# A change to a kernel

A Trainium2 kernel in Tile. Each change is traced through the code before it is run; then its result is given, and at the end why.

## The inputs

From the reference program:

~~~python
D_MODEL = 1024
BATCH = 1
SEQ = 512
DEPTH = 2
CTX_LEN = 256
GRID_W = 64
A_WIDTH = 512
A_GROUPS = 4
CHUNK = 128
B_HEADS = 8
B_QK_DIM = 64
B_V_DIM = 2 * B_QK_DIM
B_WIDTH = B_HEADS * B_V_DIM
QK_COLS = 2 * B_HEADS * B_QK_DIM
Q_BLOCK = 128
ROPE_THETA = 10000.0
C_WIDTH = 512
CONV_W = 3
N_BRANCH = 3
D_FF = 2816
EPS = 1e-6
A_U = 0
A_V = A_U + A_WIDTH
B_Q = A_V + A_WIDTH
B_K = B_Q + QK_COLS
B_V = B_K + QK_COLS
C_IN = B_V + B_WIDTH
GATE = C_IN + 3 * C_WIDTH
IN_COLS = GATE + N_BRANCH * D_MODEL
kernel_name = 'hybrid_sgu_diffattn_shortconv_dit'
_drawn_inputs = setup_inputs
def setup_inputs(seed: int = 0) -> dict:
    key = jax.random.key(seed)
    ks = jax.random.split(key, 32)
    D = D_MODEL
    def nrm(k, shape, scale):
        return jax.random.normal(k, shape, jnp.float32) * scale
    return {
        'x': nrm(ks[0], (BATCH, SEQ, D), 1.0),
        'c': nrm(ks[1], (BATCH, D), 1.0),
        'ctx': nrm(ks[2], (BATCH, CTX_LEN, D), 1.0),
        'c_ctx': nrm(ks[3], (D,), 1.0),
        'ada_w': nrm(ks[4], (DEPTH, D, 6 * D), 0.5 * D ** -0.5),
        'ada_b': nrm(ks[5], (DEPTH, 6 * D), 0.02),
        'norm1_g': 1.0 + nrm(ks[6], (DEPTH, D), 0.02),
        'norm2_g': 1.0 + nrm(ks[7], (DEPTH, D), 0.02),
        'w_in': nrm(ks[8], (DEPTH, D, IN_COLS), D ** -0.5),
        'sgu_ln_g': 1.0 + nrm(ks[9], (DEPTH, A_WIDTH), 0.02),
        'sgu_w': nrm(ks[10], (DEPTH, A_GROUPS, CHUNK, CHUNK), CHUNK ** -0.5),
        'sgu_b': 1.0 + nrm(ks[11], (DEPTH, A_GROUPS, CHUNK), 0.02),
        'q_norm_g': 1.0 + nrm(ks[12], (DEPTH, B_QK_DIM), 0.02),
        'k_norm_g': 1.0 + nrm(ks[13], (DEPTH, B_QK_DIM), 0.02),
        'lam_q1': nrm(ks[14], (DEPTH, B_QK_DIM), 0.1),
        'lam_k1': nrm(ks[15], (DEPTH, B_QK_DIM), 0.1),
        'lam_q2': nrm(ks[16], (DEPTH, B_QK_DIM), 0.1),
        'lam_k2': nrm(ks[17], (DEPTH, B_QK_DIM), 0.1),
        'subln_g': 1.0 + nrm(ks[18], (DEPTH, B_V_DIM), 0.02),
        'conv_w': nrm(ks[19], (DEPTH, CONV_W, C_WIDTH), CONV_W ** -0.5),
        'w_br_a': nrm(ks[20], (DEPTH, A_WIDTH, D), A_WIDTH ** -0.5),
        'w_br_b': nrm(ks[21], (DEPTH, B_WIDTH, D), B_WIDTH ** -0.5),
        'w_br_c': nrm(ks[22], (DEPTH, C_WIDTH, D), C_WIDTH ** -0.5),
        'w_out': nrm(ks[23], (DEPTH, D, D), D ** -0.5),
        'ffn_up': nrm(ks[24], (DEPTH, D, 2 * D_FF), D ** -0.5),
        'ffn_conv_w': nrm(ks[25], (DEPTH, CONV_W, 2 * D_FF), CONV_W ** -0.5),
        'ffn_conv_b': nrm(ks[26], (DEPTH, 2 * D_FF), 0.02),
        'ffn_down': nrm(ks[27], (DEPTH, D_FF, D), D_FF ** -0.5),
    }
def setup_inputs(seed=0):
    import zlib
    import numpy as np
    out = dict(_drawn_inputs(seed))
    spreads = {}
    factors = {'norm1_g': 4.613,
     'norm2_g': 17.838,
     'sgu_ln_g': 50.845,
     'sgu_b': 50.054,
     'q_norm_g': 32.15,
     'k_norm_g': 27.687,
     'lam_q1': 3.558,
     'lam_k1': 11.266,
     'lam_q2': 3.613,
     'lam_k2': 4.852,
     'subln_g': 200.0,
     'ffn_conv_b': 21.031}
    for name, (base, spread) in spreads.items():
        noise = np.random.default_rng([zlib.crc32(name.encode()), seed]).standard_normal(out[name].shape)
        drawn = base * np.exp(spread * noise) if base else spread * noise
        out[name] = __import__('jax').numpy.asarray(drawn.astype(out[name].dtype))
    for name, factor in factors.items():
        out[name] = (out[name] * factor).astype(out[name].dtype)
    return out
~~~

## The kernel

This version passes the check below. Parts that the changes do not touch are left out, as marked.

~~~python
import math
import numpy as np
import concourse.bass as bass
import concourse.tile as tile
from concourse import mybir
from concourse.masks import make_identity
F32 = mybir.dt.float32
F32R = mybir.dt.float32r
I32 = mybir.dt.int32
AF = mybir.ActivationFunctionType
ALU = mybir.AluOpType
AX = mybir.AxisListType
PSUM = bass.MemoryType.PSUM
DRAM = bass.MemoryType.DRAM
NL, NC, T, D = 512, 256, 768, 1024
NH, QD, VD = 8, 64, 128
FF = 2816
NFT = FF // 128
EPS = 1e-6
GROUPS = [(0, 8), (8, 16), (16, 22)]
C_U, C_VS, C_Q, C_K, C_V, C_C, C_G = 0, 512, 1024, 2048, 3072, 4096, 5632
PC_ADAB, PC_N1, PC_N2, PC_CW, PC_FW, PC_FB, PC_SUB, PC_LNG = 0, 48, 56, 64, 76, 208, 252, 253
PC_N = 257
RW_QG, RW_KG, RW_QS, RW_KS, RW_LAM, RW_N = 0, 64, 128, 192, 256, 512
N_HALF = 2 * (NH * 3 + 12 + 4 + 4 + 24 + 8 + 8 + 8 + 44 + 24)
N_ADA = 2 * 12 * 4
def weave(*gens):
    act = [[g, 0.0, float(tot)] for g, tot in gens]
    while act:
        act.sort(key=lambda e: e[1] / e[2])
        e = act[0]
        try:
            e[1] += next(e[0])
        except StopIteration:
            act.remove(e)
class Stream:
    def __init__(self, nc, dram, pool, rbufs, sbufs):
        self.nc, self.dram, self.pool = nc, dram, pool
        self.rbufs, self.sbufs = rbufs, sbufs
        self.keys, self.loaded, self.split = [], 0, 0
        self.raw, self.hl = {}, {}
    def load_to(self, n):
        n = min(n, N_HALF)
        while self.loaded < n:
            i = self.loaded
            t = self.pool.tile([128, 1024], F32, tag="wraw", bufs=self.rbufs, name="wraw")
            self.nc.sync.dma_start(t, self.dram[i])
            self.raw[i] = t
            self.loaded += 1
    def split_to(self, n):
        n = min(n, N_HALF)
        while self.split < n:
# ... lines 53 to 55 left out
            hi = self.pool.tile([128, 1024], F32R, tag="whi", bufs=self.sbufs, name="whi")
            lo = self.pool.tile([128, 1024], F32R, tag="wlo", bufs=self.sbufs, name="wlo")
# ... lines 58 to 60 left out
            self.split += 1
    def take(self, *key):
        i = len(self.keys)
        self.keys.append(key)
        self.split_to(i + 2)
        self.load_to(i + 2 + self.rbufs)
        return self.hl.pop(i)
class Raw:
    def __init__(self, nc, dram, pool, bufs):
        self.nc, self.dram, self.pool, self.bufs = nc, dram, pool, bufs
        self.keys, self.loaded, self.raw = [], 0, {}
    def load_to(self, n):
        while self.loaded < min(n, N_ADA):
            i = self.loaded
            t = self.pool.tile([128, 1024], F32, tag="araw", bufs=self.bufs, name="araw")
            self.nc.sync.dma_start(t, self.dram[i])
            self.raw[i] = t
            self.loaded += 1
    def take(self, *key):
        i = len(self.keys)
        self.keys.append(key)
        self.load_to(i + 1)
        return self.raw.pop(i)
class Net:
    def __init__(self, tc, d, out):
        self.tc, self.nc, self.d, self.out = tc, tc.nc, d, out
    def rsqrt(self, pool, v, n, tag):
        nc = self.nc
        y = pool.tile([128, n], F32, tag=tag + "y", bufs=1, name="rsy")
        t = pool.tile([128, n], F32, tag=tag + "t", bufs=1, name="rst")
        nv = pool.tile([128, n], F32, tag=tag + "n", bufs=1, name="rsn")
        nc.vector.tensor_scalar(y.bitcast(I32), v.bitcast(I32), 1, None, ALU.logical_shift_right)
        nc.vector.tensor_scalar(y.bitcast(I32), y.bitcast(I32), -1, 0x5F3759DF, ALU.mult, ALU.add)
        nc.vector.tensor_scalar(nv, v, -0.5, None, ALU.mult)
        for _ in range(3):
            nc.vector.tensor_tensor(t, y, y, ALU.mult)
            nc.vector.tensor_tensor(t, t, nv, ALU.mult)
            nc.vector.scalar_tensor_tensor(y, t, 1.5, y, ALU.add, ALU.mult)
        return y
    def split(self, hi, lo, x):
        self.nc.scalar.copy(hi, x)
        self.nc.vector.tensor_tensor(lo, x, hi.bitcast(F32), ALU.subtract)
    def gemm(self, w, ks, xs, segs, pss, c0=0, first=True, last=True):
        nc = self.nc
        hi, lo = w
        n = len(ks)
        for i, k in enumerate(ks):
            hh = hi[:, (c0 + k) * 128:(c0 + k + 1) * 128]
            hl = lo[:, (c0 + k) * 128:(c0 + k + 1) * 128]
            xh, xl = xs[k]
            st, sp = first and i == 0, last and i == n - 1
            for (o, m, _), ps in zip(segs, pss):
                nc.tensor.matmul(ps[:, :m], lhsT=hh, rhs=xh[:, o:o + m], start=st, stop=False)
                nc.tensor.matmul(ps[:, :m], lhsT=hh, rhs=xl[:, o:o + m], start=False, stop=False)
            for (o, m, _), ps in zip(segs, pss):
                nc.tensor.matmul(ps[:, :m], lhsT=hl, rhs=xh[:, o:o + m], start=False, stop=sp)
    def fm(self, key, ks=None, xs=None, segs=None, w=None, c0=0):
        segs = segs or self.segs
        w = w or self.ws.take(*key)
        pss = [self.mm.tile([128, 512], F32, tag="mm", name="mm") for _ in segs]
        self.gemm(w, ks or list(range(8)), xs or self.h, segs, pss, c0)
        return pss
    def ada_chunk(self, l, n):
        nc = self.nc
        ps = self.mm.tile([128, 512], F32, tag="mm", name="mm")
# ... lines 126 to 135 left out
        rows = self.small.tile([2, 512], F32, tag="adarow", bufs=1, name="adarow")
        nc.scalar.copy(rows, ps[0:2, :])
        pt = self.mm.tile([128, 512], F32, tag="mm", name="mm")
# ... lines 139 to 145 left out
    def ada_chunks(self, lst):
        for l, n in lst:
            yield from self.ada_chunk(l, n)
    def scales(self, l, which):
        nc = self.nc
        g = self.pc[l][:, (PC_N1, PC_N2)[which]:(PC_N1, PC_N2)[which] + 8]
        b0 = 24 * which
        res = []
        for s in range(2):
            a = self.small.tile([128, 8], F32, tag=f"A{s}", bufs=2, name="acol")
            nc.vector.scalar_tensor_tensor(a, self.mod[l][s][:, b0 + 8:b0 + 16], 1.0, g, ALU.add, ALU.mult)
            res.append((a, self.mod[l][s][:, b0:b0 + 8]))
        return res
    def sq_acc(self, pool, k, x, n):
        nc = self.nc
        if k == 0:
            self.acc = pool.tile([128, T], F32, tag="nacc", bufs=1, name="nacc")
            nc.scalar.activation(self.acc[:, :n], x[:, :n], AF.Square)
        else:
            s = pool.tile([128, T], F32, tag="nsq", bufs=2, name="nsq")
            nc.scalar.activation(s[:, :n], x[:, :n], AF.Square)
            nc.vector.tensor_tensor(self.acc[:, :n], self.acc[:, :n], s[:, :n], ALU.add)
    def norm(self, pool, l, which, xt, segs):
# ... lines 169 to 171 left out
        v = self.small.tile([128, 6], F32, tag="nv", bufs=1, name="nv")
        for b0 in range(0, nb, 4):
            b1 = min(nb, b0 + 4)
            ps = self.mm.tile([128, 512], F32, tag="mm", name="mm")
# ... lines 176 to 184 left out
        for b0 in range(0, nb, 4):
            b1 = min(nb, b0 + 4)
            ps = self.mm.tile([128, 512], F32, tag="mm", name="mm")
# ... lines 188 to 192 left out
        for k in range(8):
            hh = self.slots.tile([128, T], F32R, tag=f"H{2 * k}", name="hh")
            hl = self.slots.tile([128, T], F32R, tag=f"H{2 * k + 1}", name="hl")
            t = pool.tile([128, T], F32, tag="nsq", bufs=2, name="nt")
# ... lines 197 to 203 left out
            for o, m, s in segs:
                a, b = sc[s]
                nc.vector.scalar_tensor_tensor(hl[:, o:o + m], t[:, o:o + m], b[:, k:k + 1],
                                               hh[:, o:o + m].bitcast(F32), ALU.add, ALU.subtract)
            self.h.append((hh, hl))
            yield 3000
    def attn_setup(self, l, pool):
        nc = self.nc
        rl = self.slots.tile([128, T], F32, tag="B7", name="rl")
        row = rl[:, 0:RW_N]
        nc.sync.dma_start(row, self.d["rows"][l:l + 1, :].to_broadcast([128, RW_N]))
        cs = self.slots.tile([128, T], F32, tag="B0", name="cs")[:, 0:512].rearrange("p (i b c) -> p i b c", i=2, b=4)
        nc.sync.dma_start(cs, self.d["rope"])
        self.cosg = pool.tile([128, 2, 8, 64], F32, tag="cosg", name="cosg")
        self.sing = pool.tile([128, 2, 8, 64], F32, tag="sing", name="sing")
        self.gqk = pool.tile([128, 2, 64], F32, tag="gqk", name="gqk")
        nc.vector.tensor_scalar(row[:, RW_QG:RW_QG + 64], row[:, RW_QG:RW_QG + 64], -0.125, None, ALU.mult)
        nc.vector.tensor_scalar(row[:, RW_QS:RW_QS + 64], row[:, RW_QS:RW_QS + 64], -0.125, None, ALU.mult)
        nc.vector.tensor_copy(self.gqk, row[:, 0:128].rearrange("p (q c) -> p q c", q=2))
        for i, (tab, r0) in enumerate(((self.cosg, RW_QG), (self.sing, RW_QS))):
            for q in range(2):
                for a in range(2):
                    nc.gpsimd.tensor_tensor(
                        tab[:, q].rearrange("p (b a) c -> p b a c", a=2)[:, :, a, :], cs[:, i],
                        row[:, r0 + 64 * q:r0 + 64 * q + 64].unsqueeze(1).to_broadcast([128, 4, 64]), ALU.mult)
        lt = rl[:, 512:640].rearrange("p (i c) -> p i c", i=2)
        lam = row[:, RW_LAM:RW_LAM + 256].rearrange("p (i s c) -> p i s c", i=2, s=2)
        nc.vector.tensor_tensor(lt, lam[:, :, 0, :], lam[:, :, 1, :], ALU.mult)
        ls = pool.tile([128, 2], F32, tag="ls", name="ls")
        nc.vector.tensor_reduce(ls, lt, AX.X, ALU.add)
        nc.scalar.activation(ls, ls, AF.Exp)
        self.neglam = self.small.tile([128, 1], F32, tag="neglam", bufs=2, name="neglam")
        lam_init = 0.8 - 0.6 * math.exp(-0.3 * l)
        nc.vector.tensor_scalar(self.neglam, ls[:, 1:2], ls[:, 0:1], -lam_init, ALU.subtract, ALU.add)
    def proj(self, l, h, pool, st):
        nc = self.nc
        wa = self.ws.take("qk", l, h, 0)
        wb = self.ws.take("qk", l, h, 1)
        zs = pool.tile([128, 2, 6, 128], F32, tag="zs", bufs=1, name="zs")
        ss = pool.tile([128, 3, 8], F32, tag="ss", bufs=1, name="ss")
        for b in range(6):
            ps = self.mm.tile([128, 512], F32, tag="mm", name="mm")
            for k in range(8):
# ... lines 247 to 249 left out
                sl = slice(b * 128, b * 128 + 128)
                nc.tensor.matmul(ps[:, :256], lhsT=hh[:, sl], rhs=hi[:, c:c + 256], start=(k == 0), stop=False)
                nc.tensor.matmul(ps[:, :256], lhsT=hh[:, sl], rhs=lo[:, c:c + 256], start=False, stop=False)
                nc.tensor.matmul(ps[:, :256], lhsT=hl[:, sl], rhs=hi[:, c:c + 256], start=False, stop=(k == 7))
                if k == 3:
                    yield 1300
            nc.scalar.copy(zs[:, :, b, :], ps[:, :256].rearrange("p (q c) -> p q c", q=2))
            if b % 2:
                c = b // 2
                sq = pool.tile([128, 2, 256], F32, tag="rt", bufs=2, name="sq")
                nc.scalar.activation(sq, zs[:, :, 2 * c:2 * c + 2, :].rearrange("p q b c -> p q (b c)"), AF.Square)
                nc.vector.tensor_reduce(ss[:, c, :], sq.rearrange("p q (s c) -> p (q s) c", c=64), AX.X, ALU.add)
            yield 1300
        ssf = ss.rearrange("p c s -> p (c s)")
        nc.vector.tensor_scalar(ssf, ssf, 1.0 / QD, EPS, ALU.mult, ALU.add)
        r = self.rsqrt(pool, ssf, 24, "qk")
        w = self.ws.take("v", l, h)
        zv = self.slots.tile([128, T], F32, tag="B0", name="zv")
        for o, m, _ in ((0, 512, 0), (512, 256, 1)):
            ps = self.mm.tile([128, 512], F32, tag="mm", name="mm")
            for q in range(4):
                self.gemm(w, [2 * q, 2 * q + 1], self.h, ((o, m, 0),), (ps,), first=(q == 0), last=(q == 3))
                if q < 3:
                    yield 2.6 * m
            nc.scalar.copy(zv[:, o:o + m], ps[:, :m])
            yield 2.6 * m
        vh = pool.tile([128, 6, 128], F32R, tag="vh", bufs=2, name="vh")
        vl = pool.tile([128, 6, 128], F32R, tag="vl", bufs=2, name="vl")
        qT = pool.tile([128, 2, 2, T], F32R, tag="qT", bufs=1, name="qT")
        kT = [self.slots.tile([128, T], F32R, tag=f"B{1 + a}", name="kT") for a in range(2)]
        for c in range(3):
            zn = zs[:, :, 2 * c:2 * c + 2, :].rearrange("p q b (a e) -> p q (b a) e", a=2)
            rr = r[:, 8 * c:8 * c + 8].rearrange("p (q s) -> p q s", q=2)
            nc.vector.tensor_tensor(zn, zn, rr.unsqueeze(3).to_broadcast([128, 2, 4, 64]), ALU.mult)
            y = pool.tile([128, 2, 4, 64], F32, tag="ry", bufs=1, name="ry")
            if c < 2:
                t2 = pool.tile([128, 2, 4, 64], F32, tag="rt", bufs=2, name="rt")
                cg, sg = self.cosg[:, :, 4 * c:4 * c + 4, :], self.sing[:, :, 4 * c:4 * c + 4, :]
                nc.vector.tensor_tensor(t2[:, :, :, 0:32], zn[:, :, :, 32:64], sg[:, :, :, 0:32], ALU.mult)
                nc.vector.tensor_tensor(t2[:, :, :, 32:64], zn[:, :, :, 0:32], sg[:, :, :, 32:64], ALU.mult)
                nc.vector.tensor_tensor(y, zn, cg, ALU.mult)
                nc.gpsimd.tensor_tensor(y, y, t2, ALU.add)
            else:
                nc.vector.tensor_tensor(y, zn, self.gqk.unsqueeze(2).to_broadcast([128, 2, 4, 64]), ALU.mult)
            qk = pool.tile([128, 2, 4, 192], F32R, tag="qks", bufs=1, name="qks")
            nc.scalar.copy(qk[:, 0].rearrange("p s (v e) -> p s v e", v=3)[:, :, 0::2, :],
                           y[:, 0].unsqueeze(2).to_broadcast([128, 4, 2, 64]))
            nc.scalar.copy(qk[:, 1, :, 0:64], y[:, 1])
            nc.vector.tensor_tensor(qk[:, :, :, 64:128], y, qk[:, :, :, 0:64].bitcast(F32), ALU.subtract)
            yield 100
            t0 = c * 256
            for v in range(3):
                if v < 2 and c == 2 and l == 1:
                    continue
                pt = self.tp.tile([128, 512], F32, tag="T", name="T")
                for a in range(2):
                    for b in range(2):
                        src = qk[:, 0, 2 * b + a, 64 * v:64 * v + 128] if v < 2 else qk[:, 1, 2 * b + a, 0:128]
                        nc.tensor.transpose(pt[:, (2 * a + b) * 128:(2 * a + b + 1) * 128], src.bitcast(F32), self.ident)
                if v < 2:
                    nc.scalar.copy(qT[:, v, :, t0:t0 + 256], pt.rearrange("p (a t) -> p a t", a=2))
                else:
                    for a in range(2):
                        nc.scalar.copy(kT[a][:, t0:t0 + 256], pt[:, 256 * a:256 * a + 256])
            yield 800
        for b0, nb in ((0, 4), (4, 2)):
            pt = self.tp.tile([128, 512], F32, tag="T", name="T")
            for b in range(nb):
                nc.tensor.transpose(pt[:, b * 128:(b + 1) * 128], zv[:, (b0 + b) * 128:(b0 + b + 1) * 128], self.ident)
            pv = pt[:, :nb * 128].rearrange("p (b e) -> p b e", b=nb)
            nc.scalar.copy(vh[:, b0:b0 + nb, :], pv)
            nc.vector.tensor_tensor(vl[:, b0:b0 + nb, :], pv, vh[:, b0:b0 + nb, :].bitcast(F32), ALU.subtract)
        st["q"], st["k"], st["vh"], st["vl"] = qT, kT, vh, vl
        yield 500
    def scores(self, st, t0, k0, nk):
        nc = self.nc
        mn = self.small.tile([128, 2], F32, tag="mn", bufs=2, name="mn")
        sm = self.small.tile([128, 2], F32, tag="sm", bufs=2, name="sm")
        p = []
        for a in range(2):
            s = self.sp.tile([128, 1024], F32, tag="S", name="S")
            for v in range(2):
                for o in range(0, nk, 512):
                    m = min(512, nk - o)
                    nc.tensor.matmul(s[:, o:o + m], lhsT=st["q"][:, v, a, t0:t0 + 128],
                                     rhs=st["k"][a][:, k0 + o:k0 + o + m], start=(v == 0), stop=(v == 1))
            nc.vector.tensor_reduce(mn[:, a:a + 1], s[:, :nk], AX.X, ALU.min)
            pa = self.slots.tile([128, T], F32, tag=f"B{3 + a + 2 * (st['n'] % 2)}", name="pa")
            nc.scalar.activation(pa[:, :nk], s[:, :nk], AF.Exp, bias=mn[:, a:a + 1], scale=-1.0,
                                 accum_out=sm[:, a:a + 1])
            p.append(pa)
        st["n"] += 1
        rc = self.small.tile([128, 2], F32, tag="rc", bufs=2, name="rc")
        nc.vector.reciprocal(rc, sm)
        c1 = self.small.tile([128, 1], F32, tag="c1", bufs=2, name="c1")
        nc.vector.tensor_tensor(c1, rc[:, 1:2], self.neglam, ALU.mult)
        nc.gpsimd.tensor_scalar(p[0][:, :nk], p[0][:, :nk], rc[:, 0:1], None, ALU.mult)
        nc.vector.scalar_tensor_tensor(p[1][:, :nk], p[1][:, :nk], c1, p[0][:, :nk], ALU.mult, ALU.add)
        return p[1]
    def to_at(self, st, a, nk, j, pool):
        nc = self.nc
        if j == 0:
            st["ah"] = pool.tile([128, 6, 256], F32R, tag="ah", bufs=1, name="ah")
            st["al"] = pool.tile([128, 6, 256], F32R, tag="al", bufs=1, name="al")
        for b0 in range(0, nk // 128, 4):
            nb = min(4, nk // 128 - b0)
            pt = self.tp.tile([128, 512], F32, tag="T", name="T")
# ... lines 357 to 363 left out
    def av(self, st, kt0, nkt, yb, t0):
        nc = self.nc
        po = self.tp.tile([128, 512], F32, tag="T", name="T")
        for i in range(nkt):
            vh, vl = st["vh"][:, kt0 + i, :], st["vl"][:, kt0 + i, :]
            nc.tensor.matmul(po[:, :256], lhsT=vh, rhs=st["ah"][:, i, :], start=(i == 0), stop=False)
            nc.tensor.matmul(po[:, :256], lhsT=vh, rhs=st["al"][:, i, :], start=False, stop=False)
            nc.tensor.matmul(po[:, :256], lhsT=vl, rhs=st["ah"][:, i, :], start=False, stop=(i == nkt - 1))
        nc.scalar.copy(yb[:, t0:t0 + 256], po[:, :256])
    def attn(self, l, h, pool, st):
        yb = self.slots.tile([128, T], F32, tag=f"A{h}", name="yb")
        self.yb[h] = yb
        st["n"] = 0
        todo = []
        seq = [(0, 0, T), (128, 0, T), (256, 0, T), (384, 0, T)]
        if l == 0:
            seq += [(512, 512, NC), (640, 512, NC)]
        def fin(i, a):
            t0, k0, nk = seq[i]
            self.to_at(st, a, nk, i % 2, pool)
            if i % 2:
                return True
            return False
        pend = None
        for i, (t0, k0, nk) in enumerate(seq):
            a = self.scores(st, t0, k0, nk)
            yield 3.4 * nk / 768 * 512
            if pend is not None:
                pi, pa = pend
                if fin(pi, pa):
                    yield 500
                    tt, kk, nn = seq[pi]
                    self.av(st, kk // 128, nn // 128, yb, tt - 128)
                    yield 2000 * nn / 768
                else:
                    yield 500
            pend = (i, a)
        pi, pa = pend
        fin(pi, pa)
        yield 500
        tt, kk, nn = seq[pi]
        self.av(st, kk // 128, nn // 128, yb, tt - 128)
        yield 2000
    def subln(self, l, pool):
        nc = self.nc
        segs = self.segs
        nb = sum(s[1] for s in segs) // 128
        n = nb * 128
        v = pool.tile([128, 8 * nb], F32, tag="sv", name="sv")
        for h in range(8):
            s = self.slots.tile([128, T], F32, tag="B7", name="ssq")
            nc.scalar.activation(s[:, :n], self.yb[h][:, :n], AF.Square)
            for b0 in range(0, nb, 4):
                b1 = min(nb, b0 + 4)
                ps = self.mm.tile([128, 512], F32, tag="mm", name="mm")
                for b in range(b0, b1):
                    nc.tensor.matmul(ps[:, (b - b0) * 128:(b - b0 + 1) * 128], lhsT=s[:, b * 128:(b + 1) * 128],
                                     rhs=self.ones, start=True, stop=True)
                nc.vector.tensor_scalar(v[:, h * nb + b0:h * nb + b1],
                                        ps.rearrange("p (b c) -> p b c", c=128)[:, 0:b1 - b0, 0],
                                        1.0 / VD, EPS, ALU.mult, ALU.add)
            yield 1300
        r = self.rsqrt(pool, v, 8 * nb, "sl")
        for h in range(8):
            for o, m, _ in segs:
                ps = self.mm.tile([128, 512], F32, tag="mm", name="mm")
                for b in range(m // 128):
                    i = h * nb + o // 128 + b
                    nc.tensor.matmul(ps[:, b * 128:(b + 1) * 128], lhsT=r[:, i:i + 1].to_broadcast([128, 128]),
                                     rhs=self.ident, start=True, stop=True)
                nc.vector.scalar_tensor_tensor(self.yb[h][:, o:o + m], self.yb[h][:, o:o + m], self.subg,
                                               ps[:, :m], ALU.mult, ALU.mult)
            yield 1300
    def conv(self, dst, src, w, bias, segs, srcs=None):
        nc = self.nc
        for i, (o, m, _) in enumerate(segs):
            s = src[:, o:o + m] if srcs is None else srcs[i][:, :m]
            if bias is None:
                nc.scalar.activation(dst[:, o:o + m], s, AF.Identity, scale=w[1])
            else:
                nc.scalar.activation(dst[:, o:o + m], s, AF.Identity, scale=w[1], bias=bias)
            nc.vector.scalar_tensor_tensor(dst[:, o + 1:o + m], s[:, :m - 1], w[0], dst[:, o + 1:o + m],
                                           ALU.mult, ALU.add)
            nc.vector.scalar_tensor_tensor(dst[:, o:o + m - 1], s[:, 1:], w[2], dst[:, o:o + m - 1],
                                           ALU.mult, ALU.add)
    def branch_c(self, l, pool):
        nc = self.nc
        segs = self.segs
        n = sum(s[1] for s in segs)
        pc = self.pc[l]
        self.yc = []
        for i in range(4):
            pg = self.fm(("c", l, 1, i))
            gc = self.slots.tile([128, T], F32, tag="B4", name="gc")
            for (o, m, _), ps in zip(segs, pg):
                nc.scalar.copy(gc[:, o:o + m], ps[:, :m])
            yield 7800
            px = self.fm(("c", l, 2, i))
            p = self.slots.tile([128, T], F32, tag="B5", name="cp")
            for (o, m, _), ps in zip(segs, px):
                nc.vector.tensor_tensor(p[:, o:o + m], gc[:, o:o + m], ps[:, :m], ALU.mult)
            c = self.slots.tile([128, T], F32, tag="B6", name="cc")
            self.conv(c, p, [pc[:, PC_CW + 4 * j + i:PC_CW + 4 * j + i + 1] for j in range(3)], None, segs)
            yield 7800
            pb = self.fm(("c", l, 0, i))
            for (o, m, _), ps in zip(segs, pb):
                nc.vector.tensor_tensor(c[:, o:o + m], c[:, o:o + m], ps[:, :m], ALU.mult)
            yh = pool.tile([128, T], F32R, tag="yk", name="yh")
            yl = pool.tile([128, T], F32R, tag="yk", name="yl")
            self.split(yh[:, :n], yl[:, :n], c[:, :n])
            self.yc.append((yh, yl))
            yield 7800
    def branch_a(self, l, pool):
        nc = self.nc
        segs = self.segs
        n = sum(s[1] for s in segs)
        nb = n // 128
        pc = self.pc[l]
        wst = pool.tile([128, 4, 128], F32, tag="wst", name="wst")
        nc.sync.dma_start(wst, self.d["wst"][l])
        bb = pool.tile([128, 4, 128], F32, tag="bb", name="bb")
        nc.sync.dma_start(bb, self.d["sgub"][l:l + 1].to_broadcast([128, 4, 128]))
        vg = []
        for i in range(4):
            pv = self.fm(("vs", l, i))
            v = self.slots.tile([128, T], F32, tag=f"B{i}", name="vg")
            for (o, m, _), ps in zip(segs, pv):
                nc.scalar.activation(v[:, o:o + m], ps[:, :m], AF.Gelu_apprx_tanh)
            vg.append(v)
            yield 7800
        vt = pool.tile([128, 6, 512], F32, tag="vt", name="vt")
        mv = pool.tile([128, 6, 2], F32, tag="mv", name="mv")
        self.ya = []
        us = {}
        def ugate(g):
            pu = self.fm(("u", l, g))
            u = self.slots.tile([128, T], F32, tag=("B4", "B5")[g % 2], name="ug")
            for (o, m, _), ps in zip(segs, pu):
                nc.scalar.activation(u[:, o:o + m], ps[:, :m], AF.Gelu_apprx_tanh)
            us[g] = u
        ugate(0)
        yield 7800
        for b in range(nb):
            pt = self.mm.tile([128, 512], F32, tag="mm", name="mm")
# ... lines 508 to 510 left out
            st6 = pool.tile([128, 6], F32, tag="st6", bufs=2, name="st6")
            nc.vector.bn_stats(st6, vt[:, b, :])
            nc.vector.bn_aggr(mv[:, b, :], st6)
        ve = pool.tile([128, nb], F32, tag="ve", name="ve")
# ... lines 515 to 520 left out
        for g in range(4):
            mx = self.slots.tile([128, T], F32, tag=("B6", "B7")[g % 2], name="mx")
            lng = pc[:, PC_LNG + g:PC_LNG + g + 1]
            for o, m, _ in segs:
                ps = self.mm.tile([128, 512], F32, tag="mm", name="mm")
# ... lines 526 to 533 left out
            yh = pool.tile([128, T], F32R, tag="yk", name="yh")
            yl = pool.tile([128, T], F32R, tag="yk", name="yl")
# ... lines 536 to 541 left out
    def gate(self, l, b, j, pool):
        nc = self.nc
        pg = self.fm(("g", l, b, j))
        s = pool.tile([128, T], F32, tag="t1", bufs=2, name="sg")
        for (o, m, _), ps in zip(self.segs, pg):
            nc.scalar.activation(s[:, o:o + m], ps[:, :m], AF.Sigmoid)
        return s
    def merge_ac(self, l, pool):
        nc = self.nc
        segs = self.segs
        n = sum(s[1] for s in segs)
        self.mp = []
        for j in range(8):
            sa = self.gate(l, 0, j, pool)
            yield 7800
            w = self.ws.take("wac", l, j)
            pa = self.fm(None, ks=[0, 1, 2, 3], xs=self.ya, w=w, c0=0)
            mp = self.slots.tile([128, T], F32, tag=f"B{j}", name="mp")
            for (o, m, _), ps in zip(segs, pa):
                nc.vector.tensor_tensor(mp[:, o:o + m], sa[:, o:o + m], ps[:, :m], ALU.mult)
            pcx = self.fm(None, ks=[0, 1, 2, 3], xs=self.yc, w=w, c0=4)
            yield 7800
            sc = self.gate(l, 2, j, pool)
            for (o, m, _), ps in zip(segs, pcx):
                nc.vector.tensor_tensor(sc[:, o:o + m], sc[:, o:o + m], ps[:, :m], ALU.mult)
            nc.gpsimd.tensor_tensor(mp[:, :n], mp[:, :n], sc[:, :n], ALU.add)
            self.mp.append(mp)
            yield 7800
    def merge_b(self, l, pool):
        nc = self.nc
        segs = self.segs
        n = sum(s[1] for s in segs)
        ybs = []
        for h in range(8):
            yh = pool.tile([128, T], F32R, tag="yk", name="ybh")
            yl = pool.tile([128, T], F32R, tag="yk", name="ybl")
# ... lines 578 to 580 left out
        for j in range(8):
# ... lines 582 to 587 left out
            mh = self.slots.tile([128, T], F32R, tag=f"A{j}", name="mh")
            ml = self.slots.tile([128, T], F32R, tag=f"B{j}", name="ml")
# ... lines 590 to 592 left out
    def residual(self, x, pss, g, j, segs):
        for (o, m, s), ps in zip(segs, pss):
            self.nc.vector.scalar_tensor_tensor(x[:, o:o + m], ps[:, :m], self.mod[self.l][s][:, g + j:g + j + 1],
                                                x[:, o:o + m], ALU.mult, ALU.add)
    def w_out(self, l, pool, tmp, xt):
        n = sum(s[1] for s in self.segs)
        for j in range(8):
            po = self.fm(("wo", l, j), xs=self.m)
            self.residual(xt[j], po, 16, j, self.segs)
            self.sq_acc(tmp, j, xt[j], n)
            yield 7800
    def ffn(self, l, pool, xt, after):
        nc = self.nc
        segs = self.segs
        n = sum(s[1] for s in segs)
        pc = self.pc[l]
        for gi, (j0, j1) in enumerate(GROUPS):
            act = []
            for j in range(j0, j1):
                cs = []
                for v in range(2):
                    pu = self.fm(("up", l, v, j))
                    c = pool.tile([128, T], F32, tag=f"c{v}", bufs=2, name="cv")
# ... lines 616 to 623 left out
                ah = self.slots.tile([128, T], F32R, tag=f"A{j - j0}", name="ah")
                al = self.slots.tile([128, T], F32R, tag=f"B{j - j0}", name="al")
# ... lines 626 to 633 left out
    def run(self):
        tc, nc, d = self.tc, self.nc, self.d
        S_FULL, S_LAT = ((0, 512, 0), (512, 256, 1)), ((0, 512, 0),)
        def psum_all():
            return tc.tile_pool(name="mm", bufs=8, space=PSUM)
        def run(g):
            for _ in g:
                pass
        with tc.tile_pool(name="const", bufs=1) as const, tc.tile_pool(name="w", bufs=1) as wp, \
                tc.tile_pool(name="slots", bufs=1) as slots, tc.tile_pool(name="scr", bufs=1, space=DRAM) as scr:
            self.slots, self.small = slots, const
            cc = const.tile([128, 8, 2], F32, name="cc")
            nc.sync.dma_start(cc, d["cc"])
            self.silu = const.tile([128, 8, 2], F32, name="silu")
            nc.scalar.activation(self.silu, cc, AF.Silu)
            self.ws = Stream(nc, d["w"], wp, 2, 3)
            self.ast = Raw(nc, d["ada"], wp, 2)
            self.ast.load_to(2)
            self.ident = const.tile([128, 128], F32, name="ident")
            make_identity(nc, self.ident)
            self.ones = const.tile([128, 128], F32, name="ones")
            nc.vector.memset(self.ones, 1.0)
            self.pc, self.mod = [], []
            for l in range(2):
                t = const.tile([128, PC_N], F32, name=f"pc{l}")
                nc.sync.dma_start(t, d["pcol"][l])
                self.pc.append(t)
                self.mod.append([const.tile([128, 48], F32, name=f"mod{l}{s}") for s in range(2)])
            xscr = scr.tile([8, 128, NL], F32, name="xscr")
            self.yb = [None] * 8
            xpool = tc.tile_pool(name="x0", bufs=1)
            xp = xpool.__enter__()
            xt = []
            mmp = psum_all()
            self.mm = mmp.__enter__()
            for k in range(8):
                t = xp.tile([128, T], F32, tag=f"x{k}", name="x")
                nc.sync.dma_start(t, d["xT"][k])
                xt.append(t)
            for k in range(8):
                self.sq_acc(xp, k, xt[k], T)
            run(self.ada_chunks([(0, n) for n in range(4)]))
            ada_att = {0: [(0, n) for n in (4, 5, 6, 7, 8, 9)], 1: [(1, n) for n in (4, 5, 6, 7, 8, 9)]}
            ada_n2 = {0: [(0, 10), (0, 11), (1, 0), (1, 1), (1, 2), (1, 3)], 1: [(1, 10), (1, 11)]}
            for l in range(2):
                self.l = l
                self.segs = S_FULL
                run(self.norm(xp, l, 0, xt, S_FULL))
                mmp.__exit__(None, None, None)
                xpool.__exit__(None, None, None)
                self.segs = S_FULL if l == 0 else S_LAT
                with tc.tile_pool(name="attn", bufs=1) as ap, tc.tile_pool(name="pmm", bufs=2, space=PSUM) as self.mm, \
                        tc.tile_pool(name="ps", bufs=2, space=PSUM) as self.sp, \
                        tc.tile_pool(name="pt", bufs=2, space=PSUM) as self.tp:
                    self.attn_setup(l, ap)
                    st = [dict() for _ in range(8)]
                    run(self.proj(l, 0, ap, st[0]))
                    ada = list(ada_att[l])
                    for h in range(8):
                        gens = [(self.attn(l, h, ap, st[h]), 16000)]
                        if h < 7:
                            gens.append((self.proj(l, h + 1, ap, st[h + 1]), 26500))
                        if ada and h >= 1:
                            gens.append((self.ada_chunks([ada.pop(0)]), 7300))
                        weave(*gens)
                    run(self.ada_chunks(ada))
                mmp = psum_all()
                self.mm = mmp.__enter__()
                lam_init = 0.8 - 0.6 * math.exp(-0.3 * l)
                self.subg = const.tile([128, 1], F32, tag="subg", bufs=1, name="subg")
                nc.vector.tensor_scalar(self.subg, self.pc[l][:, PC_SUB:PC_SUB + 1], 1.0 - lam_init, None, ALU.mult)
                with tc.tile_pool(name="yk", bufs=16) as yk:
                    class PP:
                        def __init__(self, tmp):
                            self.tmp = tmp
                        def tile(self, shape, dt, tag=None, bufs=None, name=None):
                            if tag == "yk":
                                return yk.tile(shape, dt, tag=tag, name=name)
                            return self.tmp.tile(shape, dt, tag=tag, bufs=bufs or 1, name=name)
                    with tc.tile_pool(name="tmpa", bufs=1) as tmp:
                        pp = PP(tmp)
                        weave((self.branch_c(l, pp), 93600), (self.subln(l, pp), 20800))
                        run(self.branch_a(l, pp))
                    with tc.tile_pool(name="tmpb", bufs=1) as tmp:
                        pp = PP(tmp)
                        run(self.merge_ac(l, pp))
                        run(self.merge_b(l, pp))
                xpool = tc.tile_pool(name=f"x{l + 1}", bufs=1)
                xp = xpool.__enter__()
                xt = []
                n = sum(s[1] for s in self.segs)
                for k in range(8):
                    t = xp.tile([128, T], F32, tag=f"x{k}", name="x")
                    nc.sync.dma_start(t[:, :n], d["xT"][k] if l == 0 else xscr[k])
                    xt.append(t)
                run(self.w_out(l, xp, xp, xt))
                weave((self.norm(xp, l, 1, xt, self.segs), 26000), (self.ada_chunks(ada_n2[l]), 41000))
                with tc.tile_pool(name="ff", bufs=1) as fp:
                    def after(mt):
                        if l == 0:
                            nc.sync.dma_start(xscr[mt], xt[mt][:, :NL])
                            self.sq_acc(xp, mt, xt[mt], T)
                        else:
                            nc.sync.dma_start(self.out[mt], xt[mt][:, :NL])
                    run(self.ffn(l, fp, xt, after))
            mmp.__exit__(None, None, None)
            xpool.__exit__(None, None, None)
        assert len(self.ws.keys) == N_HALF and len(self.ast.keys) == N_ADA, (len(self.ws.keys), len(self.ast.keys))
def build(nc, shapes):
    d = {n: nc.dram_tensor(n, s, F32, kind="ExternalInput").ap() for n, s in shapes.items()}
    out = nc.dram_tensor("outT", (8, 128, NL), F32, kind="ExternalOutput").ap()
    with tile.TileContext(nc) as tc:
        net = Net(tc, d, out)
        with tc.manual_schedule():
            net.run()
    return net
SHAPES = {
# ... lines 751 to 753 left out
def d_perm():
    return np.array([a * 32 + s * 16 + f for s in range(2) for a in range(2) for f in range(16)])
# ... lines 756 to 765 left out
def ktile(a):
    k, n = a.shape[0] // 128, a.shape[1]
    return a.reshape(k, 128, n).transpose(1, 0, 2).reshape(128, k * n)
# ... lines 769 to 804 left out
def cols(a):
    return a.reshape(-1, 128).T
# ... lines 807 to 833 left out
def kernel(**inputs):
    import concourse.bacc as bacc
    from concourse.bass_utils import run_bass_kernel_spmd
    x = {n: np.asarray(a) for n, a in inputs.items()}
    nc = bacc.Bacc("TRN2", target_bir_lowering=False, num_devices=1)
    net = build(nc, SHAPES)
    r = run_bass_kernel_spmd(nc, [layout(x, net)], core_ids=[0])
    o = r.results[0]["outT"]
    return np.ascontiguousarray(o.reshape(D, NL).T).reshape(1, NL, D)
~~~

## The check

Each version is built for the chip and then run in the instruction-level simulator with its race detector on. The run must end, and the outputs must be finite and agree with the reference within bounds. A version can fail by a data race, a semaphore race, a deadlock, NaN or inf, wrong values, a read of memory that it has not written, or a refusal by the build. The simulator fills memory that was never written with NaN and refuses most reads of bytes that still belong to an earlier tile. Tile gives a tile its slot at its first write; tiles of one tag take their slots in the order in which the code first writes them, while other ready work may be reordered; a deadlock over slots is found when the kernel is built.

## Change 1, to the kernel above

~~~diff
--- before.py
+++ after.py
@@ -235,7 +235,7 @@
         self.neglam = self.small.tile([128, 1], F32, tag="neglam", bufs=2, name="neglam")
         lam_init = 0.8 - 0.6 * math.exp(-0.3 * l)
         nc.vector.tensor_scalar(self.neglam, ls[:, 1:2], ls[:, 0:1], -lam_init, ALU.subtract, ALU.add)
-    def proj(self, l, h, pool, st):
+    def qk_proj(self, l, h, pool, st):
         nc = self.nc
         wa = self.ws.take("qk", l, h, 0)
         wb = self.ws.take("qk", l, h, 1)
@@ -260,9 +260,60 @@
                 nc.scalar.activation(sq, zs[:, :, 2 * c:2 * c + 2, :].rearrange("p q b c -> p q (b c)"), AF.Square)
                 nc.vector.tensor_reduce(ss[:, c, :], sq.rearrange("p q (s c) -> p (q s) c", c=64), AX.X, ALU.add)
             yield 1300
-        ssf = ss.rearrange("p c s -> p (c s)")
+        st["zs"], st["ss"] = zs, ss
+    def qk_norm(self, l, h, pool, st):
+        nc = self.nc
+        ssf = st["ss"].rearrange("p c s -> p (c s)")
         nc.vector.tensor_scalar(ssf, ssf, 1.0 / QD, EPS, ALU.mult, ALU.add)
-        r = self.rsqrt(pool, ssf, 24, "qk")
+        st["r"] = self.rsqrt(pool, ssf, 24, "qk")
+    def qk_rope(self, l, c, pool, st):
+        nc = self.nc
+        zn = st["zs"][:, :, 2 * c:2 * c + 2, :].rearrange("p q b (a e) -> p q (b a) e", a=2)
+        rr = st["r"][:, 8 * c:8 * c + 8].rearrange("p (q s) -> p q s", q=2)
+        nc.vector.tensor_tensor(zn, zn, rr.unsqueeze(3).to_broadcast([128, 2, 4, 64]), ALU.mult)
+        y = pool.tile([128, 2, 4, 64], F32, tag="ry", bufs=1, name="ry")
+        if c < 2:
+            t2 = pool.tile([128, 2, 4, 64], F32, tag="rt", bufs=2, name="rt")
+            cg, sg = self.cosg[:, :, 4 * c:4 * c + 4, :], self.sing[:, :, 4 * c:4 * c + 4, :]
+            nc.vector.tensor_tensor(t2[:, :, :, 0:32], zn[:, :, :, 32:64], sg[:, :, :, 0:32], ALU.mult)
+            nc.vector.tensor_tensor(t2[:, :, :, 32:64], zn[:, :, :, 0:32], sg[:, :, :, 32:64], ALU.mult)
+            nc.vector.tensor_tensor(y, zn, cg, ALU.mult)
+            nc.vector.tensor_tensor(y, y, t2, ALU.add)
+        else:
+            nc.vector.tensor_tensor(y, zn, self.gqk.unsqueeze(2).to_broadcast([128, 2, 4, 64]), ALU.mult)
+        qs = pool.tile([128, 4, 192], F32R, tag="qs", bufs=1, name="qs")
+        ks = pool.tile([128, 4, 128], F32R, tag="ks", bufs=1, name="ks")
+        nc.scalar.copy(qs.rearrange("p s (v e) -> p s v e", v=3)[:, :, 0::2, :],
+                       y[:, 0].unsqueeze(2).to_broadcast([128, 4, 2, 64]))
+        nc.scalar.copy(ks[:, :, 0:64], y[:, 1])
+        nc.vector.tensor_tensor(qs[:, :, 64:128], y[:, 0], qs[:, :, 0:64].bitcast(F32), ALU.subtract)
+        nc.vector.tensor_tensor(ks[:, :, 64:128], y[:, 1], ks[:, :, 0:64].bitcast(F32), ALU.subtract)
+        return qs, ks
+    def qk_tr(self, l, h, pool, st):
+        nc = self.nc
+        qT = pool.tile([128, 2, 2, T], F32R, tag="qT", bufs=1, name="qT")
+        kT = [self.slots.tile([128, T], F32R, tag=f"B{1 + a}", name="kT") for a in range(2)]
+        for c in range(3):
+            qs, ks = self.qk_rope(l, c, pool, st)
+            yield 10
+            t0 = c * 256
+            for v in range(3):
+                if v < 2 and c == 2 and l == 1:
+                    continue
+                pt = self.tp.tile([128, 512], F32, tag="T", name="T")
+                for a in range(2):
+                    for b in range(2):
+                        src = qs[:, 2 * b + a, 64 * v:64 * v + 128] if v < 2 else ks[:, 2 * b + a, :]
+                        nc.tensor.transpose(pt[:, (2 * a + b) * 128:(2 * a + b + 1) * 128], src.bitcast(F32), self.ident)
+                if v < 2:
+                    nc.scalar.copy(qT[:, v, :, t0:t0 + 256], pt.rearrange("p (a t) -> p a t", a=2))
+                else:
+                    for a in range(2):
+                        nc.scalar.copy(kT[a][:, t0:t0 + 256], pt[:, 256 * a:256 * a + 256])
+                yield 430
+        st["q"], st["k"] = qT, kT
+    def v_proj(self, l, h, pool, st):
+        nc = self.nc
         w = self.ws.take("v", l, h)
         zv = self.slots.tile([128, T], F32, tag="B0", name="zv")
         for o, m, _ in ((0, 512, 0), (512, 256, 1)):
@@ -273,45 +324,13 @@
                     yield 2.6 * m
             nc.scalar.copy(zv[:, o:o + m], ps[:, :m])
             yield 2.6 * m
+        st["zv"] = zv
+    def v_tr(self, l, h, pool, st):
+        nc = self.nc
+        zv = st["zv"]
         vh = pool.tile([128, 6, 128], F32R, tag="vh", bufs=2, name="vh")
         vl = pool.tile([128, 6, 128], F32R, tag="vl", bufs=2, name="vl")
-        qT = pool.tile([128, 2, 2, T], F32R, tag="qT", bufs=1, name="qT")
-        kT = [self.slots.tile([128, T], F32R, tag=f"B{1 + a}", name="kT") for a in range(2)]
-        for c in range(3):
-            zn = zs[:, :, 2 * c:2 * c + 2, :].rearrange("p q b (a e) -> p q (b a) e", a=2)
-            rr = r[:, 8 * c:8 * c + 8].rearrange("p (q s) -> p q s", q=2)
-            nc.vector.tensor_tensor(zn, zn, rr.unsqueeze(3).to_broadcast([128, 2, 4, 64]), ALU.mult)
-            y = pool.tile([128, 2, 4, 64], F32, tag="ry", bufs=1, name="ry")
-            if c < 2:
-                t2 = pool.tile([128, 2, 4, 64], F32, tag="rt", bufs=2, name="rt")
-                cg, sg = self.cosg[:, :, 4 * c:4 * c + 4, :], self.sing[:, :, 4 * c:4 * c + 4, :]
-                nc.vector.tensor_tensor(t2[:, :, :, 0:32], zn[:, :, :, 32:64], sg[:, :, :, 0:32], ALU.mult)
-                nc.vector.tensor_tensor(t2[:, :, :, 32:64], zn[:, :, :, 0:32], sg[:, :, :, 32:64], ALU.mult)
-                nc.vector.tensor_tensor(y, zn, cg, ALU.mult)
-                nc.gpsimd.tensor_tensor(y, y, t2, ALU.add)
-            else:
-                nc.vector.tensor_tensor(y, zn, self.gqk.unsqueeze(2).to_broadcast([128, 2, 4, 64]), ALU.mult)
-            qk = pool.tile([128, 2, 4, 192], F32R, tag="qks", bufs=1, name="qks")
-            nc.scalar.copy(qk[:, 0].rearrange("p s (v e) -> p s v e", v=3)[:, :, 0::2, :],
-                           y[:, 0].unsqueeze(2).to_broadcast([128, 4, 2, 64]))
-            nc.scalar.copy(qk[:, 1, :, 0:64], y[:, 1])
-            nc.vector.tensor_tensor(qk[:, :, :, 64:128], y, qk[:, :, :, 0:64].bitcast(F32), ALU.subtract)
-            yield 100
-            t0 = c * 256
-            for v in range(3):
-                if v < 2 and c == 2 and l == 1:
-                    continue
-                pt = self.tp.tile([128, 512], F32, tag="T", name="T")
-                for a in range(2):
-                    for b in range(2):
-                        src = qk[:, 0, 2 * b + a, 64 * v:64 * v + 128] if v < 2 else qk[:, 1, 2 * b + a, 0:128]
-                        nc.tensor.transpose(pt[:, (2 * a + b) * 128:(2 * a + b + 1) * 128], src.bitcast(F32), self.ident)
-                if v < 2:
-                    nc.scalar.copy(qT[:, v, :, t0:t0 + 256], pt.rearrange("p (a t) -> p a t", a=2))
-                else:
-                    for a in range(2):
-                        nc.scalar.copy(kT[a][:, t0:t0 + 256], pt[:, 256 * a:256 * a + 256])
-            yield 800
+        st["vh"], st["vl"] = vh, vl
         for b0, nb in ((0, 4), (4, 2)):
             pt = self.tp.tile([128, 512], F32, tag="T", name="T")
             for b in range(nb):
@@ -319,8 +338,33 @@
             pv = pt[:, :nb * 128].rearrange("p (b e) -> p b e", b=nb)
             nc.scalar.copy(vh[:, b0:b0 + nb, :], pv)
             nc.vector.tensor_tensor(vl[:, b0:b0 + nb, :], pv, vh[:, b0:b0 + nb, :].bitcast(F32), ALU.subtract)
-        st["q"], st["k"], st["vh"], st["vl"] = qT, kT, vh, vl
-        yield 500
+            yield 430
+    def c_fill(self, l, pool, scr):
+        nc = self.nc
+        segs = self.segs
+        n = sum(s[1] for s in segs)
+        pc = self.pc[l]
+        def half(b, i, evac):
+            w = self.ws.take("c", l, b, i)
+            for o, m, _ in segs:
+                ps = self.mm.tile([128, 512], F32, tag="mm", name="mm")
+                for q in range(4):
+                    self.gemm(w, [2 * q, 2 * q + 1], self.h, ((o, m, 0),), (ps,), first=(q == 0), last=(q == 3))
+                    if q == 3:
+                        evac(o, m, ps)
+                    yield 2.6 * m
+        def mul(dst):
+            def f(o, m, ps):
+                nc.vector.tensor_tensor(dst[:, o:o + m], dst[:, o:o + m], ps[:, :m], ALU.mult)
+            return f
+        for i in range(4):
+            p = self.slots.tile([128, T], F32, tag="B7", name="cp")
+            yield half(1, i, lambda o, m, ps: nc.scalar.copy(p[:, o:o + m], ps[:, :m]))
+            yield half(2, i, mul(p))
+            c = pool.tile([128, T], F32, tag="cc", bufs=1, name="cc")
+            self.conv(c, p, [pc[:, PC_CW + 4 * j + i:PC_CW + 4 * j + i + 1] for j in range(3)], None, segs)
+            yield half(0, i, mul(c))
+            nc.sync.dma_start(scr[i][:, :n], c[:, :n])
     def scores(self, st, t0, k0, nk):
         nc = self.nc
         mn = self.small.tile([128, 2], F32, tag="mn", bufs=2, name="mn")
@@ -446,33 +490,17 @@
                                            ALU.mult, ALU.add)
             nc.vector.scalar_tensor_tensor(dst[:, o:o + m - 1], s[:, 1:], w[2], dst[:, o:o + m - 1],
                                            ALU.mult, ALU.add)
-    def branch_c(self, l, pool):
-        nc = self.nc
-        segs = self.segs
-        n = sum(s[1] for s in segs)
-        pc = self.pc[l]
+    def load_c(self, l, pool, scr):
+        n = sum(s[1] for s in self.segs)
         self.yc = []
         for i in range(4):
-            pg = self.fm(("c", l, 1, i))
-            gc = self.slots.tile([128, T], F32, tag="B4", name="gc")
-            for (o, m, _), ps in zip(segs, pg):
-                nc.scalar.copy(gc[:, o:o + m], ps[:, :m])
-            yield 7800
-            px = self.fm(("c", l, 2, i))
-            p = self.slots.tile([128, T], F32, tag="B5", name="cp")
-            for (o, m, _), ps in zip(segs, px):
-                nc.vector.tensor_tensor(p[:, o:o + m], gc[:, o:o + m], ps[:, :m], ALU.mult)
-            c = self.slots.tile([128, T], F32, tag="B6", name="cc")
-            self.conv(c, p, [pc[:, PC_CW + 4 * j + i:PC_CW + 4 * j + i + 1] for j in range(3)], None, segs)
-            yield 7800
-            pb = self.fm(("c", l, 0, i))
-            for (o, m, _), ps in zip(segs, pb):
-                nc.vector.tensor_tensor(c[:, o:o + m], c[:, o:o + m], ps[:, :m], ALU.mult)
+            c = self.slots.tile([128, T], F32, tag=f"B{4 + i}", name="cl")
+            self.nc.sync.dma_start(c[:, :n], scr[i][:, :n])
             yh = pool.tile([128, T], F32R, tag="yk", name="yh")
             yl = pool.tile([128, T], F32R, tag="yk", name="yl")
             self.split(yh[:, :n], yl[:, :n], c[:, :n])
             self.yc.append((yh, yl))
-            yield 7800
+            yield 1000
     def branch_a(self, l, pool):
         nc = self.nc
         segs = self.segs
@@ -660,6 +688,7 @@
                 self.pc.append(t)
                 self.mod.append([const.tile([128, 48], F32, name=f"mod{l}{s}") for s in range(2)])
             xscr = scr.tile([8, 128, NL], F32, name="xscr")
+            cscr = scr.tile([4, 128, T], F32, name="cscr")
             self.yb = [None] * 8
             xpool = tc.tile_pool(name="x0", bufs=1)
             xp = xpool.__enter__()
@@ -687,15 +716,34 @@
                         tc.tile_pool(name="pt", bufs=2, space=PSUM) as self.tp:
                     self.attn_setup(l, ap)
                     st = [dict() for _ in range(8)]
-                    run(self.proj(l, 0, ap, st[0]))
+                    cgen = self.c_fill(l, ap, cscr)
                     ada = list(ada_att[l])
+                    def fill(count):
+                        while count:
+                            g = next(cgen, None)
+                            if g is None:
+                                return
+                            yield from g
+                            count -= 1
+                    chalf = 7800 if l == 0 else 5200
+                    def prep(h, amount):
+                        self.qk_norm(l, h, ap, st[h])
+                        run(self.v_proj(l, h, ap, st[h]))
+                        weave((self.qk_tr(l, h, ap, st[h]), 4000), (fill(amount), amount * chalf))
+                        run(self.v_tr(l, h, ap, st[h]))
+                    run(self.qk_proj(l, 0, ap, st[0]))
+                    prep(0, 2)
                     for h in range(8):
                         gens = [(self.attn(l, h, ap, st[h]), 16000)]
                         if h < 7:
-                            gens.append((self.proj(l, h + 1, ap, st[h + 1]), 26500))
+                            gens.append((self.qk_proj(l, h + 1, ap, st[h + 1]), 15700))
+                        else:
+                            gens.append((fill(99), 3 * chalf))
                         if ada and h >= 1:
                             gens.append((self.ada_chunks([ada.pop(0)]), 7300))
                         weave(*gens)
+                        if h < 7:
+                            prep(h + 1, 1)
                     run(self.ada_chunks(ada))
                 mmp = psum_all()
                 self.mm = mmp.__enter__()
@@ -712,8 +760,8 @@
                             return self.tmp.tile(shape, dt, tag=tag, bufs=bufs or 1, name=name)
                     with tc.tile_pool(name="tmpa", bufs=1) as tmp:
                         pp = PP(tmp)
-                        weave((self.branch_c(l, pp), 93600), (self.subln(l, pp), 20800))
-                        run(self.branch_a(l, pp))
+                        run(self.load_c(l, pp, cscr))
+                        weave((self.branch_a(l, pp), 62000), (self.subln(l, pp), 40000))
                     with tc.tile_pool(name="tmpb", bufs=1) as tmp:
                         pp = PP(tmp)
                         run(self.merge_ac(l, pp))
~~~

### Trace

1. Hunks in order.
- `proj` is cut into `qk_proj`, `qk_norm`, `qk_rope`, `qk_tr`, `v_proj` and `v_tr`, with results passed through `st`. Tags: zs, ss, qk*, ry, rt, qT, B0, B1, B2, vh, vl, mm and T.
- Tag `qks` (6144 B) becomes `qs` (3072 B) plus `ks` (2048 B). The rope add moves from GpSimd to Vector.
- `c_fill` is new. It uses slot `B7` for `p`, attn tag `cc` (bufs=1, 3072 B), `mm` banks, keys `("c", l, b, i)` and a DMA to `cscr`.
- `branch_c` becomes `load_c`, which reads `cscr` into slots B4..B7 and writes 8 `yk` tiles.
- `cscr` is a new DRAM tile, [4,128,768].
- `run` gets `fill`, `prep` and new weave lists. `subln` is now woven with `branch_a`.

2. Generator plumbing. `c_fill` yields `half(...)` objects, and `fill` does `yield from g`. Does every half run? Per layer, `prep(0, 2)` takes 2, `prep(h + 1, 1)` for h=0..6 takes 7, and `fill(99)` at h=7 takes the last 3, so 12 = 4×3. After the twelfth, `next(cgen, None)` resumes `c_fill`, issues `dma_start(scr[3]...)`, and returns None. All four rows are stored.
The lambda captures `p` by name. It runs while `p` is still the tile of the current i, because `c_fill` is suspended at that yield. `mul(p)` and `mul(c)` bind at the call.

3. Arithmetic of `c_fill`. Half 1 copies the gate into `p`. Half 2 multiplies by x. The conv into `c` is traced at the next resume, half 0 multiplies `c`, and then it is stored. That is the product order of the deleted `branch_c`. Within `half`, q=0 starts and q=3 stops one PSUM group in its own bank, and `evac` follows the q=3 gemm. For l=1, `segs` is S_LAT because `self.segs` is assigned before `cgen` first runs. Columns 0..511 are written and `load_c` reads `c[:, :n]` with n=512.

4. Who else wants `B7` while `p` lives across a whole head? `scores` uses `B{3 + a + 2 * (n % 2)}`, which is B3..B6. `kT` uses B1 and B2, and `zv` uses B0. `rl` in `attn_setup` takes B7, but its last readers are all in the setup, traced before the first `p`. The next `p` is first written after conv of the previous i. Nothing collides.

5. `cc` with one slot: `c` for i+1 is first written in conv, after the DMA of `c` i was traced. Tile makes that write wait for the DMA's completion. The DMA sits on the sync queue behind weight loads and waits for the Vector multiply of half 0. That multiply needs weights whose loads and splits were traced earlier, so there is no cycle through the queue.

6. Weight slots. `take` at index i splits through i+1 with `sbufs` 3. For a qk pair at i and i+1, the second take splits i+2 into the slot of i-1. Is i-1 done by then? It is a `v` or `c` half. `v_proj` is run to its end. Each fill half finishes inside the `prep` weave, before the next `qk_proj` starts. At h=7 no other taker runs. Raw tiles: `load_to(i + 4)` loads i+2 and i+3 into slots whose splits are already traced. The stream order differs, but `keys` records it. The per-layer key count is still 24 + 12 and so on, so the `N_HALF` assert holds. `half_of` and `layout` are partly left out, but the `c` key keeps its form.

7. `mm` has 2 banks during attention. Can `fill`, which holds one bank across yields, meet `ada_chunk`? `ada` has 6 entries, popped at h=1..6, so at h=7 it is empty and `fill(99)` runs beside `attn` only. In `prep`, `fill` runs beside `qk_tr`, which uses `tp`. At h=1..6 `qk_proj` holds one `ps` across its k==3 yield beside `ada_chunk`. The inner lines of `ada_chunk` are left out. In the printed ones `rows` is copied from its `ps` before `pt` is taken, so one bank for each side suffices.

8. Values handed over in `st`. `zs` and `ss` are set at the end of `qk_proj`, before `prep`. `r` is set in `qk_norm`, which is a plain function and runs when called. `zv` is set before `v_tr`. `q`, `k`, `vh` and `vl` are all set before `attn` of that head. `qT` has bufs=1: head h+1 writes it in `prep(h + 1)`, after the weave with `attn(h)` ended. `zs` of h is read by `qk_rope` before `qk_proj(h + 1)` writes it. `vh` and `vl` have two slots.

9. Layout of `qs` and `ks`. The copy fills columns 0..63 and 128..191 with the high part, and the subtract fills 64..127 with the low part. v=0 reads [hi, lo], v=1 reads [lo, hi], and `ks` reads [hi, lo]. These match the old slices. All operands are SBUF on Scalar or Vector. The moved add is also SBUF to SBUF, both inputs starting at partition 0, so the quadrant hang in the Trainium skill's "VectorE: DVE Perf Modes" does not arise.

10. Space in the attention phase, per partition, limit 224 - 16 = about 208 KiB, or about 212,800 B (the Trainium skill, "SBUF — State Buffer").
- w: (2+3+3+2)×4096 = 40960.
- slots: 32×3072 = 98304.
- const, padded to 32 B: cc and silu 128, ident and ones 1024, pc 2112, mod 768, adarow 2048, acol 128, nv 32, the rsqrt tiles of `norm` 192, mn/sm/rc/c1 256, neglam 64, subg 32; 6784 in all.
- attn after the change: cosg and sing 8192, gqk 512, ls 32, zs 6144, ss 96, rt 4096, rsqrt 288, vh and vl 12288, qT 12288, ry 2048, qs and ks 5120, ah and al 12288, cc 3072; 66464 in all.

The total is 212512, which leaves about 300 B. `to_at` and `ada_chunk` are partly left out and could hold a small tile, so this stays open, though the printed tiles fit.

11. `cscr` ordering. `load_c` issues DMAs from `cscr` after the DMA writes, possibly on the same queue. The queue alone would not order them, by the Trainium skill's "DMA: Bandwidth & Descriptors". Both go through a Tile DRAM tile, so Tile places a completion wait, as `xscr[k]` written in `after` and read at the next layer's start requires too. In layer 1 the writes wait for layer 0's reads in the same way.

12. `subln` beside `branch_a`: both use `B7` (`ssq`, and `mx` for odd g), and perhaps rsqrt tags in left-out lines. Yields of `branch_a` are 7800/62000 = 0.126 each: vg at 0.126, 0.252, 0.377, 0.503, then `ugate(0)` at 0.629. `subln` advances 1300/40000 = 0.0325 per yield, so 16 yields end at 0.52. All its work is traced before `branch_a` goes past 0.629 into the bn loop, `ve` and `mx`. No tag is shared while live. `mm` now has 8 banks: two for `fm` and one for `subln`. `load_c`'s B7 tile is read by `split` before `ssq` takes the slot. `yk` gets 8 + 8 of 16.

13. Forecast. No printed line yields a wrong order, a missing writer or a slot cycle. The riskiest new access is the `cscr` round trip, closed by Tile's tracking of the DRAM tile and the final `next(cgen, None)`, which issues the fourth store. The remaining doubt is the roughly 300 B left in SBUF, which hidden tiles could use up. A pass is expected.

Verdict before the run: it passes the check (chance of passing: 83 in 100).

### Result

The version passed the check.

## Why change 1 passed

A near version deadlocked:

~~~text
DeadlockException: Deadlock detected!
Tile whi_899 (needed by I-901, InstTensorCopy from kernel.py::58) is waiting for a slot of tag 'whi' (without tag= or offset=, a tile's tag is its name) of pool 'w' (bufs=3); all of that tag's slots are held by whi_672, whi_781, whi_893.
Tile wraw_903 (needed by I-904, InstDMACopy from kernel.py::47) is waiting for a slot of tag 'wraw' (without tag= or offset=, a tile's tag is its name) of pool 'w' (bufs=2); all of that tag's slots are held by wraw_785, wraw_897.
[cut]
~~~

From that version to this one:

~~~diff
--- before.py
+++ after.py
@@ -354,13 +354,15 @@
                         evac(o, m, ps)
                     yield 2.6 * m
+        def mul(dst):
+            def f(o, m, ps):
+                nc.vector.tensor_tensor(dst[:, o:o + m], dst[:, o:o + m], ps[:, :m], ALU.mult)
+            return f
         for i in range(4):
             p = self.slots.tile([128, T], F32, tag="B7", name="cp")
+            yield half(1, i, lambda o, m, ps: nc.scalar.copy(p[:, o:o + m], ps[:, :m]))
+            yield half(2, i, mul(p))
             c = pool.tile([128, T], F32, tag="cc", bufs=1, name="cc")
-            yield from half(1, i, lambda o, m, ps: nc.scalar.copy(p[:, o:o + m], ps[:, :m]))
-            yield from half(2, i, lambda o, m, ps: nc.vector.tensor_tensor(
-                p[:, o:o + m], p[:, o:o + m], ps[:, :m], ALU.mult))
             self.conv(c, p, [pc[:, PC_CW + 4 * j + i:PC_CW + 4 * j + i + 1] for j in range(3)], None, segs)
-            yield from half(0, i, lambda o, m, ps: nc.vector.tensor_tensor(
-                c[:, o:o + m], c[:, o:o + m], ps[:, :m], ALU.mult))
+            yield half(0, i, mul(c))
             nc.sync.dma_start(scr[i][:, :n], c[:, :n])
     def scores(self, st, t0, k0, nk):
@@ -717,23 +719,19 @@
                     cgen = self.c_fill(l, ap, cscr)
                     ada = list(ada_att[l])
-                    def pull(ns):
-                        for c in cgen:
-                            ns -= c
-                            if ns <= 0:
+                    def fill(count):
+                        while count:
+                            g = next(cgen, None)
+                            if g is None:
                                 return
-                    def fill(ns):
-                        for c in cgen:
-                            yield c
-                            ns -= c
-                            if ns <= 0:
-                                return
-                    ctot = 94000 if l == 0 else 62400
+                            yield from g
+                            count -= 1
+                    chalf = 7800 if l == 0 else 5200
                     def prep(h, amount):
                         self.qk_norm(l, h, ap, st[h])
                         run(self.v_proj(l, h, ap, st[h]))
-                        weave((self.qk_tr(l, h, ap, st[h]), 4000), (fill(amount), amount))
+                        weave((self.qk_tr(l, h, ap, st[h]), 4000), (fill(amount), amount * chalf))
                         run(self.v_tr(l, h, ap, st[h]))
                     run(self.qk_proj(l, 0, ap, st[0]))
-                    prep(0, ctot * 0.15)
+                    prep(0, 2)
                     for h in range(8):
                         gens = [(self.attn(l, h, ap, st[h]), 16000)]
@@ -741,10 +739,10 @@
                             gens.append((self.qk_proj(l, h + 1, ap, st[h + 1]), 15700))
                         else:
-                            gens.append((fill(1e9), ctot * 0.3))
+                            gens.append((fill(99), 3 * chalf))
                         if ada and h >= 1:
                             gens.append((self.ada_chunks([ada.pop(0)]), 7300))
                         weave(*gens)
                         if h < 7:
-                            prep(h + 1, ctot * 0.08)
+                            prep(h + 1, 1)
                     run(self.ada_chunks(ada))
                 mmp = psum_all()
~~~

The change is most exposed where `c_fill` shares the weight stream with `qk_proj`. Tag `whi` has three slots, and `take` at index i runs `split_to(i + 2)`, so it splits tile i+1. If a c half at index j is unfinished when `qk_proj` takes j+1 and j+2, the second take splits j+3, which needs the slot of j. The matmuls that would free j are traced later.

The near version allowed this. Its `fill(ns)` stopped on a time budget. The first call got 94000 × 0.15 = 14100. A half costs 4 × 1331.2 + 4 × 665.6 = 7987.2, so the second stops after six of its eight yields, with two gemm steps still to read `w`. `qk_proj` for head 1 follows.

The message fits: `whi_899` waits while `whi_672`, `whi_781` and `whi_893` hold all three slots. They are likely the half-used c tile and the two qk tiles. `wraw_903` likely waits behind it, since raw tiles are freed by splits.

The passing version has `c_fill` yield whole halves, and `fill` runs `yield from g` before `count -= 1`. Each half is therefore traced to its end inside `prep`. At h = 7 `fill(99)` runs beside `attn` only. The ring sizes and `take` come from the code; the slot wait comes from the message.

On a chip. No chip run of this version is shown, and a pass in the simulator leaves that open.

The trace in hindsight. The forecast was right. Step 6 decided it: "Each fill half finishes inside the `prep` weave, before the next `qk_proj` starts."

Step 6 is loose in "It is a `v` or `c` half": before a qk pair of heads 1 to 7 the preceding tile is always a c half, since `v_proj` runs before the fill. The phrase is false for layer 1's first pair, where the preceding tile comes from the end of layer 0. Step 6 is also false in "loads i+2 and i+3": after the first take, tile i+2 was already loaded by the take before, so each take loads i+3 alone. That does not change its conclusion.

Step 11 is false in "read at the next layer's start": `xscr[k]` is loaded after layer 1's attention and merges.

The pass settles step 10's doubt: the build fitted despite the margin of about 300 B. Step 7 rested partly on left-out lines of `ada_chunk`, step 12 on those of `branch_a`.

To carry over. When a resumable generator takes tiles from a ring shared with other code, check whether it can pause before the last read of a taken tile, and count how many further takes run before it resumes.
